# A change to a kernel

A Trainium2 kernel in Tile. Each change is traced through the code before it is run; then its result is given, and at the end why.

## The inputs

From the reference program:

~~~python
D_MODEL = 1024
BATCH = 1
SEQ = 2048
DEPTH = 1
GRID_W = 64
HEAD_DIM = 64
NA_HEADS = D_MODEL // 256
NA_WIDTH = NA_HEADS * HEAD_DIM
NA_KR_MAX = 8
NA_KC = 16
MLA_HEADS = D_MODEL // 128
MLA_NOPE = 64
MLA_ROPE = 32
MLA_V = 64
MLA_Q_RANK = 384
MLA_KV_RANK = 256
MLA_WIDTH = MLA_HEADS * MLA_V
ROPE_THETA = 10000.0
Q_BLOCK = 128
CONV_WIDTH = D_MODEL // 4
CONV_K = 3
D_MIX = NA_WIDTH + MLA_WIDTH + CONV_WIDTH
D_IN = 3 * NA_WIDTH + MLA_Q_RANK + MLA_KV_RANK + MLA_ROPE + 3 * CONV_WIDTH
OUT_GROUPS = D_MIX // HEAD_DIM
D_FF = -(-8 * D_MODEL // (3 * 256)) * 256
EPS = 1e-6
kernel_name = 'hybrid_na_mla_shortconv_encoder'
_drawn_inputs = setup_inputs
def setup_inputs(seed: int = 0) -> dict:
    key = jax.random.key(seed)
    ks = jax.random.split(key, 24)
    f32 = jnp.float32
    def dense(k, shape, fan_in, mult=1.0):
        return jax.random.normal(k, shape, f32) * (mult * fan_in ** -0.5)
    def gain(k, shape):
        return 1.0 + 0.05 * jax.random.normal(k, shape, f32)
    def small(k, shape, s):
        return s * jax.random.normal(k, shape, f32)
    L = DEPTH
    return {
        'x': jax.random.normal(ks[0], (BATCH, SEQ, D_MODEL), f32),
        'c': jax.random.normal(ks[1], (BATCH, D_MODEL), f32),
        'positions': jnp.broadcast_to(jnp.arange(SEQ, dtype=jnp.int32), (BATCH, SEQ)),
        'norm1_g': gain(ks[2], (L, D_MODEL)),
        'norm2_g': gain(ks[3], (L, D_MODEL)),
        'w_ada': dense(ks[4], (L, D_MODEL, 6 * D_MODEL), D_MODEL, 0.5),
        'b_ada': small(ks[5], (L, 6 * D_MODEL), 0.02),
        'w_in': dense(ks[6], (L, D_MODEL, D_IN), D_MODEL),
        'na_q_g': gain(ks[7], (L, HEAD_DIM)),
        'na_k_g': gain(ks[8], (L, HEAD_DIM)),
        'na_rpb': small(ks[9], (L, NA_HEADS, 2 * NA_KR_MAX - 1, 2 * NA_KC - 1), 0.05),
        'mla_q_a_g': gain(ks[10], (L, MLA_Q_RANK)),
        'mla_kv_a_g': gain(ks[11], (L, MLA_KV_RANK)),
        'mla_w_uq': dense(ks[12], (L, MLA_Q_RANK, MLA_HEADS * (MLA_NOPE + MLA_ROPE)), MLA_Q_RANK),
        'mla_w_ukv': dense(ks[13], (L, MLA_KV_RANK, MLA_HEADS * (MLA_NOPE + MLA_V)), MLA_KV_RANK),
        'mla_qn_g': gain(ks[14], (L, MLA_NOPE)),
        'mla_kn_g': gain(ks[15], (L, MLA_NOPE)),
        'mla_qr_g': gain(ks[16], (L, MLA_ROPE)),
        'mla_kr_g': gain(ks[17], (L, MLA_ROPE)),
        'conv_w': dense(ks[18], (L, CONV_K, CONV_WIDTH), CONV_K),
        'conv_b': small(ks[19], (L, CONV_WIDTH), 0.02),
        'out_norm_g': gain(ks[20], (L, D_MIX)),
        'w_out': dense(ks[21], (L, D_MIX, D_MODEL), D_MIX),
        'w_gu': dense(ks[22], (L, D_MODEL, 2 * D_FF), D_MODEL),
        'w_down': dense(ks[23], (L, D_FF, D_MODEL), D_FF),
    }
def setup_inputs(seed=0):
    import zlib
    import numpy as np
    out = dict(_drawn_inputs(seed))
    spreads = {}
    factors = {'norm1_g': 3.715,
     'norm2_g': 4.034,
     'na_q_g': 8.0,
     'na_k_g': 8.0,
     'na_rpb': 8.0,
     'mla_q_a_g': 8.0,
     'mla_kv_a_g': 5.076,
     'mla_qn_g': 8.0,
     'mla_kn_g': 8.0,
     'mla_qr_g': 8.0,
     'mla_kr_g': 8.0,
     'conv_b': 64.0,
     'out_norm_g': 4.079}
    for name, (base, spread) in spreads.items():
        noise = np.random.default_rng([zlib.crc32(name.encode()), seed]).standard_normal(out[name].shape)
        drawn = base * np.exp(spread * noise) if base else spread * noise
        out[name] = __import__('jax').numpy.asarray(drawn.astype(out[name].dtype))
    for name, factor in factors.items():
        out[name] = (out[name] * factor).astype(out[name].dtype)
    return out
~~~

## The kernel

This version passes the check below. Parts that the changes do not touch are left out, as marked.

~~~python
import math
from collections import deque
from contextlib import ExitStack
from functools import partial
import numpy as np
import concourse.bass as bass
import concourse.tile as tile
from concourse import mybir
from concourse.masks import make_identity
from concourse._compat import with_exitstack
F32 = mybir.dt.float32
F32R = mybir.dt.float32r
# ... lines 13 to 17 left out
ET = mybir.EngineType
PSUM = bass.MemoryType.PSUM
DRAM = bass.MemoryType.DRAM
P = 128
T = 2048
D = 1024
KD = D // P
CH = 512
NCH = T // CH
# ... lines 27 to 35 left out
FF = 2816
NFF = FF // P
# ... lines 38 to 55 left out
RWIN = [(0, 11), (4, 15), (12, 15), (20, 12)]
# ... lines 57 to 68 left out
def encoder_trunk(ctx: ExitStack, tc: tile.TileContext, x, cols, pos, inv, rg, ind, sel, b_ada, w_ada, w_adat, crow, w_in, w_conv3,
# ... lines 70 to 72 left out
    dma = nc.sync.dma_start
# ... lines 74 to 78 left out
    wdt = scratch([2 * FF, CH], "wdt")
# ... lines 80 to 111 left out
    with ExitStack() as c1:
# ... lines 113 to 142 left out
        def ada_load(i, f, e):
            wt = ada.tile([P, D], F32, name="wt")
            r0 = (2 * i + e) * D + f * P
            dma(wt, w_adat[r0:r0 + P])
# ... lines 147 to 156 left out
        def ada_rows(dst, c0, j):
            js = slice(j * CH, (j + 1) * CH)
            st = {}
            def load(k0):
                if k0 == 0:
                    dma(dst[:, js], b_ada[:, c0 + j * CH:c0 + (j + 1) * CH].broadcast_to([P, CH]))
                    st["acc"] = adacc.tile([P, CH], F32, name="acc")
                acc = st["acc"]
                wt = ada.tile([P, 2, CH], F32, name="wt")
                dma(wt, w_ada[k0 * P:(k0 + 2) * P, c0 + j * CH:c0 + (j + 1) * CH].rearrange("(k p) n -> p k n", p=P))
                for k in range(2):
                    ck = cact[:, k0 + k:k0 + k + 1]
                    if k0 + k == 0:
                        v.tensor_scalar(acc, wt[:, k], ck, None, ALU.mult)
                    else:
                        v.scalar_tensor_tensor(acc, wt[:, k], ck, acc, ALU.mult, ALU.add)
            def put():
                ps = bank_tp()
                pe.matmul(ps, ones_f, st["acc"], start=True, stop=True)
                v.tensor_tensor(out=dst[:, js], in0=dst[:, js], in1=ps, op=ALU.add)
            return [partial(load, k0) for k0 in range(0, KD, 2)] + [lambda: None, lambda: None, put]
# ... lines 178 to 182 left out
        def rope_tables():
# ... lines 184 to 199 left out
            v.tensor_scalar(rn, rn, MAGIC, None, ALU.subtract)
# ... lines 201 to 220 left out
        def split_w(raw, kk, n, eng=v):
# ... lines 222 to 224 left out
            eng.tensor_tensor(out=lo[:, :kk, :n], in0=raw[:, :kk, :n], in1=hi[:, :kk, :n].bitcast(F32),
                              op=ALU.subtract)
# ... lines 227 to 234 left out
        stream, loaded, split, taken = [], [], [], [0]
        def load_upto(n):
            while len(loaded) < min(n, len(stream)):
                loaded.append(load_raw(stream[len(loaded)][0]))
        def split_upto(n, eng=v):
            while len(split) < min(n, len(stream)):
                _, kk, w = stream[len(split)]
                e = g if len(split) > KD + 1 and len(split) % 2 == 0 else eng
# ... lines 243 to 249 left out
        side, slow, rare, ticks = deque(), deque(), deque(), [0]
# ... lines 251 to 261 left out
        def tok_major(ps, hT, nk, n, k, hi, lo):
            first, last = k == 0, k == nk - 1
# ... lines 264 to 266 left out
            for t in range(NTT):
                sl = slice(t * P, (t + 1) * P)
                pe.matmul(ps[t][:, :n], th[:, sl], hi, start=first, stop=False)
# ... lines 270 to 278 left out
        def proj(hT, nk, n, before=None):
# ... lines 280 to 288 left out
        def transposes(src, w):
            tp = bank_tp()
            for t in range(NTT):
                pe.transpose(out=tp[:w, t * P:(t + 1) * P], in_=src(t), identity=ident)
            return tp
        def split_scaled(tp, hi, lo, gcol, w=P):
            s.activation(hi, tp, AF.Copy, scale=gcol)
            v.scalar_tensor_tensor(lo, tp, gcol, hi.bitcast(F32), ALU.mult, ALU.subtract)
# ... lines 297 to 315 left out
        def modulate(tp, hT, f, eng, scalar=False):
# ... lines 317 to 324 left out
            eng.tensor_tensor(out=tl, in0=hf, in1=th.bitcast(F32), op=ALU.subtract)
# ... lines 326 to 374 left out
        def t_ckv(c, a, ckvT):
# ... lines 376 to 383 left out
            def flip_r():
# ... lines 385 to 388 left out
                v.tensor_tensor(out=el[:ROPE], in0=tp[:ROPE], in1=eh[:ROPE].bitcast(F32), op=ALU.subtract)
# ... lines 390 to 409 left out
        def t_nqk(c, qk):
            csl = slice(c * CH, (c + 1) * CH)
            def flip(j):
# ... lines 413 to 415 left out
                if j < 2:
# ... lines 417 to 421 left out
                    g.tensor_tensor(out=el, in0=tg, in1=eh.bitcast(F32), op=ALU.subtract)
# ... lines 423 to 438 left out
        def feat_major(ps, hT, k, hi, lo):
            first, last = k == 0, k == KD - 1
            th, tl = hT[k]
            for i in range(3):
                sl = slice(i * P, (i + 1) * P)
                pe.matmul(ps[i], hi[:, sl], th, start=first, stop=False)
# ... lines 445 to 458 left out
        def conv(c, j, ps, gc=None):
# ... lines 460 to 473 left out
            if c == NCH - 1:
# ... lines 475 to 521 left out
        def t_uq(c, a, grp):
# ... lines 523 to 532 left out
            def flip_r():
# ... lines 534 to 537 left out
                v.tensor_tensor(out=el, in0=tp, in1=eh.bitcast(F32), op=ALU.subtract)
# ... lines 539 to 562 left out
        def queue_w(parts, nk, n):
            for k0, kk in steps(nk):
                stream.append((parts(k0, kk), kk, n))
        w_cq = cols_of(w_in, 768, QR)
        for k0 in range(0, KD, 2):
            stream += [(w_cq(k0, 2), 2, QR), (w_conv(0, k0), 2, 3 * P)]
        for c in range(NCH):
# ... lines 570 to 579 left out
            if c == NCH - 1:
                queue_w(cols_of(w_ukv, CH, CH), 2, CH)
            queue_w(lambda k0, kk: w_conv(1, k0), KD, 3 * P)
            if c < NCH - 1:
# ... lines 584 to 586 left out
        with ExitStack() as c0:
            for name, n in (("tp", 1), ("mm", 7)):
                banks[name] = c0.enter_context(tc.tile_pool(name=name + "0", bufs=n, reuse_waits="tile", space=PSUM))
            with tc.manual_schedule(engines={ET.PE, ET.Activation, ET.DVE, ET.Pool, ET.SP}):
# ... lines 591 to 642 left out
        def drain():
            while side:
                tick()
        with tc.manual_schedule(engines={ET.PE, ET.SP}):
            for c in range(NCH):
                lastc = c == NCH - 1
# ... lines 649 to 654 left out
                drain()
# ... lines 656 to 664 left out
                drain()
# ... lines 666 to 669 left out
                drain()
# ... lines 671 to 673 left out
                drain()
# ... lines 675 to 694 left out
    with ExitStack() as c3:
# ... lines 696 to 716 left out
        def load_rest(h, q3):
# ... lines 718 to 721 left out
            heads[h][5] = lambda r, qc: q3[qc * len(q3) // NCH][r, qc * CH % (T // len(q3)):][:, :CH]
# ... lines 723 to 734 left out
        mla = [(h, qc) for h in range(MH) for qc in range(NCH)]
        mxs = {}
        with ExitStack() as c2:
# ... lines 738 to 756 left out
            def load_unit(r, cg):
                r0, nr = RWIN[r]
# ... lines 759 to 765 left out
                for e in range(4):
                    n = len(range(e, nr, 4))
                    dma(vt[e * wc:(e + 1) * wc, :n], rows[:, r0 + e:r0 + nr:4])
# ... lines 769 to 776 left out
            def scores(r, cg, h):
                r0, nr = RWIN[r]
# ... lines 779 to 782 left out
                for i in range(2):
                    kw = nks[i][:, h].rearrange("p (r q) -> p r q", q=GW)[:, r0:r0 + nr, c0:c0 + wc]
# ... lines 785 to 827 left out
            S1, S2 = 3, 5
            M0 = len(units) - 22
            NKA = (len(raws) - 18, len(raws) - 4)
            with tc.manual_schedule(engines={ET.SP}):
                with tc.high_priority():
                    for c in range(NCH):
# ... lines 834 to 843 left out
                for i in range(len(units) + S2):
# ... lines 845 to 859 left out
                    if 0 <= i - S1 < len(units):
                        pts[i - S1] = flip(*units[i - S1], prs.pop(i - S1))
                    w = i - S2
                    if 0 <= w < len(units) and w % 2:
                        r, cg, h = units[w]
                        values(r, cg, h // 2, (pts.pop(w - 1), pts.pop(w)))
                hds.append(mk3("hdb", 1, side="right"))
                load_head(1)
        mk = mk3
        tTa = mk4("tTa", 1)
        small = mk4("small3", 4)
        t2 = mk4("t2", 6)
        dwr = mk4("dwr", 4)
        c5 = ctx.enter_context(ExitStack())
        sqp = c5.enter_context(tc.tile_pool(name="sqp", bufs=1, reuse_waits="tile"))
        k3p = c5.enter_context(tc.tile_pool(name="k3p", bufs=1, reuse_waits="tile"))
        k3 = k3p.tile([P, T // 2], F32R, name="k3")
        for e in range(2):
            dma(k3[e * HD:e * HD + ROPE].bitcast(F32).rearrange("p (t n) -> p t n", n=P),
                krl.rearrange("p (t e n) -> p t e n", e=2, n=P)[:, :, e])
            dma(k3[e * HD + ROPE:e * HD + ROPE + 1].bitcast(F32), krh[ROPE:, :T // 2])
        q3s = tTa.tile([P, 2, T], F32R, name="q3s", tag="tl")
        load_rest(0, [q3s[:, 0]])
        acp = c5.enter_context(tc.tile_pool(name="acp", bufs=2, reuse_waits="tile"))
        pw = mk("pw", 6)
        ms = mk("ms", 1)
        mo = mk("mo", 1)
        pmi = mk("pmi", 1, space=PSUM)
        pso = mk("pso", 1, space=PSUM)
        pst = mk("pst", 2, space=PSUM)
        def tmp(dt=F32):
            return t2.tile([P, CH], dt, name="t2")
        indf = sqp.tile([P, KD * 16], F32, name="indf")
        selr = sqp.tile([48, KD * P], F32R, name="selr")
        rhl = sqp.tile([48, CH], F32R, name="rhl")
        v.memset(rhl.bitcast(F32), 0.0)
        dma(indf, ind)
        for hf in range(2):
            it = tmp()
            dma(it[:48], sel[:, hf * CH:(hf + 1) * CH])
            v.tensor_copy(selr[:, hf * CH:(hf + 1) * CH], it[:48])
        def dw_load(w, row0, k0, n, c0):
            kk = min(2, n - k0)
            raw = dwr.tile([P, 2, CH], F32, name="draw")
            dma(raw[:, :kk], w[row0 + k0 * P:row0 + (k0 + kk) * P, c0:c0 + CH].rearrange("(k p) n -> p k n", p=P))
            return raw, kk
        def wd_combos():
            hr = FF // 2
            wt = tTa.tile([P, KD, CH], F32, name="wt", tag="th")
            blocks = lambda k: [wt[:, 4 * (k % 2) + e] for e in range(4)]
            def load(k):
                for e, t in enumerate(blocks(k)):
# ... lines 912 to 926 stand in the diff
            e2 = sqp.tile([16, CH], F32, name="e2")
            g.memset(e2, EPS)
            dma(e2[4:12], s2d[:, csl])
            halves = lambda ap: ap.rearrange("(f p) n -> p f n", p=P)
            def load(f0):
                f1 = f0 + 2
                dma(mh_[:, f0:f1].bitcast(F32), halves(mixT[f0 * P:f1 * P, csl]))
            load(0)
            load(6)
            st = bank()
            raws, sqs = {}, []
            order = (0, 1, 6, 7, 2, 3, 4, 5)
            def stats():
                for e in range(4):
                    f, sq = sqs.pop(0)
                    pe.matmul(st[e * 32:e * 32 + 16], indf[:, f * 16:(f + 1) * 16], sq, start=f in order[:4],
                              stop=f in order[4:], skip_group_check=True)
            for i, f in enumerate(order):
                raw = mh_[:, f].bitcast(F32)
                raws[f] = raw
                sq = tmp()
                if c > 1:
                    g.tensor_tensor(out=sq, in0=raw, in1=raw, op=ALU.mult)
                else:
                    s.activation(sq, raw, AF.Square)
                sqs.append((f, sq))
                if i in (1, 3):
                    load(order[i + 3])
                if i % per == per - 1:
                    yield
                if i == 5:
                    stats()
            yield
            stats()
            yield
            v2 = tmp()
            for o in range(0, P, 32):
                v.scalar_tensor_tensor(v2[:16], st[o:o + 16], 1.0 / HD, v2[:16] if o else e2, ALU.mult, ALU.add)
            s.activation(e2, v2[:16], AF.Ln)
            r2 = tmp()
            s.activation(r2[:16], e2, AF.Exp, scale=-0.5)
            yield
            w2 = tmp()
            v.tensor_tensor(out=w2[:16], in0=r2[:16], in1=r2[:16], op=ALU.mult)
            v.scalar_tensor_tensor(w2[:16], w2[:16], -0.5, v2[:16], ALU.mult, ALU.mult)
            v.scalar_tensor_tensor(e2, w2[:16], 1.5, r2[:16], ALU.add, ALU.mult)
            s.activation(rhl[:16], e2, AF.Copy)
            v.tensor_tensor(out=rhl[32:], in0=e2, in1=rhl[:16].bitcast(F32), op=ALU.subtract)
            yield
            yield
            for f in range(KD):
                if f % bper == 0:
                    yield
                ps = bank()
                pe.matmul(ps, selr[:, f * P:(f + 1) * P], rhl, start=True, stop=True)
                vv = tmp()
                v.scalar_tensor_tensor(vv, raws[f], colt[:, C_ON + f:C_ON + f + 1], ps, ALU.mult, ALU.mult)
                s.activation(mh_[:, f], vv, AF.Copy)
                adders[f % 2].tensor_tensor(out=ml_[:, f], in0=vv, in1=mh_[:, f].bitcast(F32), op=ALU.subtract)
# ... lines 986 to 1016 left out
            g.tensor_tensor(out=o2, in0=o2, in1=o[:HD], op=ALU.add)
            dma(mixT[256 + h * HD:256 + (h + 1) * HD, qc * CH:(qc + 1) * CH], o2)
        def sums(u, tl, stage):
            h, qc = u
            acc = tl["acc"]
            if u == mla[-1]:
                pass
            elif stage == 0:
                g.tensor_tensor(out=acc[:, 0], in0=acc[:, 0], in1=acc[:, 1], op=ALU.add)
            elif stage == 1:
                tl["ah"] = mo.tile([P, CH], F32R, name="ah")
                s.activation(tl["ah"], acc[:, 0], AF.Copy)
            elif stage == 2:
                tl["al"] = mo.tile([P, CH], F32R, name="al")
                g.tensor_tensor(out=tl["al"], in0=acc[:, 0], in1=tl["ah"].bitcast(F32), op=ALU.subtract)
            elif stage == 3:
                tl["sp"] = pmi.tile([P, CH], F32, name="mi")
                pe.matmul(tl["sp"][:1], ones_r[:, 0:1], tl["ah"], start=True, stop=False)
                pe.matmul(tl["sp"][:1], ones_r[:, 0:1], tl["al"], start=False, stop=True)
            else:
                s2 = ms.tile([1, CH], F32, name="s2")
                s.activation(s2, tl["sp"][:1], AF.Square, scale=math.sqrt(EPS))
                dma(s2d[h:h + 1, qc * CH:(qc + 1) * CH], s2)
        def score(u, kp, st, part):
            h, qc = u
            q1, q2, k1, k2, _, q3 = heads[h]
            qsl = slice(qc * CH, (qc + 1) * CH)
            first = part == (kp % 2)
            for e in range(2):
                if part:
                    r = slice(e * HD, e * HD + ROPE + 1)
                    pe.matmul(st[:, e], k3[r, kp * P:(kp + 1) * P], q3(r, qc), start=first, stop=not first,
                              skip_group_check=True)
                else:
                    ks = slice((2 * kp + e) * P, (2 * kp + e + 1) * P)
                    pe.matmul(st[:, e], k1[:, ks], q1[:, qsl], start=first, stop=False, skip_group_check=True)
                    pe.matmul(st[:, e], k2[:, ks], q2[:, qsl], start=False, stop=not first, skip_group_check=True)
        def new_st():
            return pst.tile([P, 2, CH], F32, name="st")
        def weights(u, kp, st, tl):
            p = pw.tile([P, 2, CH], F32, name="p32")
            s.activation(p, st, AF.Exp, scale=SC)
            tl["p"][kp] = p
        def add_sums(kp, tl):
            acc, p = tl["acc"], tl["p"]
            if kp:
                a = p[0] if kp == 1 else acc
                g.tensor_tensor(out=acc[:, 0], in0=a[:, 0], in1=p[kp][:, 0], op=ALU.add)
                v.tensor_tensor(out=acc[:, 1], in0=a[:, 1], in1=p[kp][:, 1], op=ALU.add)
        for u in mla[:2]:
            put_max(u, gather_max(u))
        state = {}
# ... lines 1069 to 1075 stand in the diff
                tail = ui >= len(mla) - 2
                prev = mla[ui - 1] if ui else None
                nxt = mla[ui + 2] if u and ui + 2 < len(mla) else None
                if u:
                    h, qc = u
                    if kp == 0:
                        state[u] = dict(p={}, op=None, acc=acp.tile([P, 2, CH], F32, name="acc"))
                        if nxt:
                            mxs[nxt] = new_max()
                    if kp == 4 and qc == 0 and 0 < h < MH - 1:
                        load_head(h + 1)
                    tl = state[u]
                    if kp == 4 and qc == 0 and h < MH - 1:
                        load_rest(h + 1, [q3s[:, (h + 1) % 2]] if h + 1 < MH - 1 else
                                  [dwr.tile([P, 2 * CH], F32R, name="q3", tag="draw") for _ in range(2)])
                    sts = [new_st()]
                    score(u, kp, sts[0], 0)
                    if n == 20:
                        s.preload_act_table_set("natural_log_exp_and_others")
                    if nxt:
                        max_step(*nxt, kp, mxs[nxt])
                    score(u, kp, sts[0], 1)
                    weights(u, kp, sts[0], tl)
                    sts.append(new_st())
                    score(u, kp + 1, sts[1], 1)
                if n and n - 2 < nslots:
                    add_sums((n - 1) % NP, state[mla[(n - 1) // NP]])
                if tail and u:
                    next(side, None)
                if n and n - 2 < nslots:
                    pu, pk = mla[(n - 2) // NP], (n - 2) % NP
                    ptl = state[pu]
                    if pk == 0:
                        ptl["op"] = pso.tile([P, CH], F32, name="op")
                    pv(pu, pk, ptl)
                    pv(pu, pk + 1, ptl)
                    if pk == NP - 2:
                        finish(pu, ptl)
                if u:
                    if nxt:
                        max_step(*nxt, kp + 1, mxs[nxt])
                    add_sums(kp, tl)
                    score(u, kp + 1, sts[1], 0)
                    weights(u, kp + 1, sts[1], tl)
                    if kp == 0 and ui + 1 < len(mla) and mla[ui + 1] in mxs:
                        m4 = gather_max(mla[ui + 1])
                    if kp == 2 and m4 is not None:
                        put_max(mla[ui + 1], m4)
                        m4 = None
                if n >= 16 and kp >= 4:
                    next(combos, None)
                if prev and kp == 4:
                    join(prev, state[prev])
                if prev:
                    for stage, at in enumerate((0, 2, 2, 4, 4)):
                        if kp == at:
# ... lines 1132 to 1149 left out
    egp = c5.enter_context(tc.tile_pool(name="egp", bufs=2, reuse_waits="tile"))
    PAIRS = NCH // 2
    KH = KD // 2
    NK = NFF // 2
# ... lines 1154 to 1164 left out
    stream, loaded, units, done = [], list(pre), [], []
    def item(raws, load, prep, n):
        stream.append((raws, load, prep))
        units.extend((len(stream) - 1, e) for e in range(n))
    def unit_split(raw, e):
# ... lines 1170 to 1172 left out
        v.tensor_tensor(out=w[:, 1], in0=raw[:, e], in1=w[:, 0].bitcast(F32), op=ALU.subtract)
        return w
    ORDER = ("B11", "T2", "B21", "T3", "T1", "T4", "B22")
    LEFT = ("A11", "S2", "A12", "S3", "S1", "A22", "S4")
# ... lines 1177 to 1181 left out
                c0 = u * FF + (j * NK + f) * P
                dma(raw[:, :, j * P:(j + 1) * P],
                    w_gu[kh * KH * P:(kh + 1) * KH * P, c0:c0 + P].rearrange("(k p) n -> p k n", p=P))
            raws.append(raw)
        return {"raw": raws}
    def gate_prep(st, e):
        r0, r1 = st["raw"]
        blocks = {"B11": r0[:, :, :P], "B12": r0[:, :, P:], "B21": r1[:, :, :P], "B22": r1[:, :, P:]}
        name = ORDER[e]
        def comb(out, a, b, op):
            t = t2.tile([P, KH, P], F32, name="t2")
            g.tensor_tensor(out=t, in0=a, in1=b, op=op)
            st[out] = t
        if name == "T2":
            comb("T1", blocks["B12"], blocks["B11"], ALU.subtract)
            comb("T2", blocks["B22"], st["T1"], ALU.subtract)
        elif name == "T3":
            comb("T3", blocks["B22"], blocks["B12"], ALU.subtract)
        elif name == "T4":
            comb("T4", blocks["B21"], st["T2"], ALU.subtract)
        src = blocks.get(name)
        if src is None:
            src = st[name]
        w = wsp.tile([P, 2, KH, P], F32R, name="whl")
        s.activation(w[:, 0], src, AF.Copy)
        v.tensor_tensor(out=w[:, 1], in0=src, in1=w[:, 0].bitcast(F32), op=ALU.subtract)
        return w
    def down_rows(name):
        if name[0] == "B":
            return w_down, (int(name[1]) - 1) * NK * P, (int(name[2]) - 1) * CH
        return wdt, (int(name[1]) - 1) * NK * P, 0
    act_row = lambda p, op: (p * 7 + LEFT.index(op)) * NK * P
    for c in range(NCH):
        for half in range(2):
            for k0 in range(0, KD, 2):
                item(1, partial(dw_load, w_out, 0, k0, KD, half * CH), unit_split, 2)
    for p in range(PAIRS):
        for f in range(NK):
            if f or p:
                for u in range(2):
                    item(2, partial(gate_load, f, u), gate_prep, 7)
            else:
                for u in range(2):
                    item(2, partial(gate_load, f, u), gate_prep, 0)
                i = len(stream) - 2
                units.extend((i + u, e) for es in (range(3), range(3, 7)) for u in range(2) for e in es)
        for op, name in zip(LEFT, ORDER):
            w, r0, c0 = down_rows(name)
            for k0 in range(0, NK, 2):
                item(1, partial(dw_load, actd, act_row(p, op), k0, NK, 0), unit_split, 0)
                item(1, partial(dw_load, w, r0, k0, NK, c0), unit_split, 0)
# ... lines 1233 to 1244 stand in the diff
            j += 1
        while len(loaded) < min(j, len(stream)):
            loaded.append(stream[len(loaded)][1]())
        while len(done) < min(i + 4, len(units)):
            k, e = units[len(done)]
            if k >= len(loaded):
                break
            done.append(stream[k][2](loaded[k], e))
        return done[i]
    def step(side, n=1):
        for _ in range(n):
            for gen in side:
                next(gen, None)
    def drain(side):
        for gen in side:
            for _ in gen:
                pass
    def three(ps, th, tl, wh, wl, first, last):
        pe.matmul(ps, th, wh, start=first, stop=False, skip_group_check=True)
        pe.matmul(ps, th, wl, start=False, stop=False, skip_group_check=True)
        pe.matmul(ps, tl, wh, start=False, stop=last, skip_group_check=True)
    pending = []
    def stores():
        while pending:
            dma(*pending.pop(0))
    def tokens(c, t):
        return slice(c * CH + t * P, c * CH + (t + 1) * P)
    def last_sums(acc, u):
        yield
        sp = bank()
        for e in range(2):
            pe.matmul(sp[:1], ones_f[:, 0:1], acc[:, e], start=e == 0, stop=e == 1)
        t = tmp()
        s.activation(t[:1], sp[:1], AF.Square, scale=math.sqrt(EPS))
        dma(s2d[u[0]:u[0] + 1, u[1] * CH:(u[1] + 1) * CH], t[:1])
    def out_proj(c, lhs, side, x1=None):
        for half in range(2):
            hs = slice(half * CH, (half + 1) * CH)
            ps = [bank() for _ in range(NTT)]
            xs = []
            for k in range(KD):
                w = unit_next()
                if k == 2:
                    stores()
                if k == 3:
                    for t in range(NTT):
                        xx = xsp.tile([P, CH], F32, name="xs") if x1 is None else x1[:, t, hs]
                        dma(xx, x[tokens(c, t), hs])
                        xs.append(xx)
                th, tl = lhs[k]
                for t in range(NTT):
                    sl = slice(t * P, (t + 1) * P)
# ... lines 1297 to 1303 stand in the diff
                    s.activation(eg, xs[t], AF.Square, accum_out=ss2[:, t, half:half + 1])
                pending.append((x1d[tokens(c, t), hs], xs[t]))
        drain(side)
    def norm2(x1, h):
        yield
        ss = small.tile([P, NTT, 2], F32, name="ss3")
        for t in range(NTT):
            for hf in range(2):
                s.activation(tmp(), x1[:, t, hf * CH:(hf + 1) * CH], AF.Square, accum_out=ss[:, t, hf:hf + 1])
            if t % 2:
                yield
        s1 = small.tile([P, NTT], F32, name="s13")
        v.reduce_sum(s1, ss, axis=AX.X)
        rs = small.tile([P, NTT], F32, name="rs3")
        rstd(rs, s1, NTT, 1.0 / D)
        yield
        for t in range(NTT):
            v.tensor_scalar(x1[:, t], x1[:, t], rs[:, t:t + 1], None, ALU.mult)
        yield
        yield
        for f in range(KD):
            yield
            tp = bank()
            for t in range(NTT):
                pe.transpose(out=tp[:, t * P:(t + 1) * P], in_=x1[:, t, f * P:(f + 1) * P], identity=ident)
            s.activation(h[:, f], tp, AF.Identity, scale=a2[:, f:f + 1], bias=b2[:, f:f + 1])
    def norm2_later():
        s1 = small.tile([P, NTT], F32, name="s12", bufs=1)
        v.reduce_sum(s1, ss2, axis=AX.X)
        rstd(rs2, s1, NTT, 1.0 / D)
        def load(i, half):
            xa = n2.tile([P, CH], F32, name="xa")
            dma(xa, x1d[tokens(2, i), half * CH:(half + 1) * CH])
            return xa
        def flip(i, half, xa):
            tp = bank()
            for j in range(KH):
                pe.transpose(out=tp[:, j * P:(j + 1) * P], in_=xa[:, j * P:(j + 1) * P], identity=ident)
            h = n2.tile([P, KH, P], F32, name="h2")
            for j in range(KH):
                f = half * KH + j
                s.activation(h[:, j], tp[:, j * P:(j + 1) * P], AF.Identity, scale=a2[:, f:f + 1], bias=b2[:, f:f + 1])
            return h
        for i in range(2 * NTT):
            if i < NTT:
                rs = rs2[:, i:i + 1]
            else:
                ss = small.tile([P, 2], F32, name="ss4")
                rs = small.tile([P, 1], F32, name="rs4")
                for half in range(2):
                    xa = load(i, half)
                    yield
                    s.activation(bank(), xa, AF.Square, accum_out=ss[:, half:half + 1])
                s1 = small.tile([P, 1], F32, name="s14")
                v.tensor_tensor(out=s1, in0=ss[:, 0:1], in1=ss[:, 1:2], op=ALU.add)
                rstd(rs, s1, 1, 1.0 / D)
                yield
            for half in range(2):
                xa = load(i, half)
                yield
                v.tensor_scalar(xa, xa, rs, None, ALU.mult)
                if i < NTT:
                    yield
                h = flip(i, half, xa)
                yield
                dma(h2d[half * CH:(half + 1) * CH, tokens(2, i)].rearrange("(j p) n -> p j n", p=P), h)
    PLACE = {"A11": "th", "S2": "tl", "A12": "q1", "S3": "m0", "S1": "m1", "A22": "q0", "S4": "q2"}
    def block(name):
        return blk.tile([P, KD, CH], F32, name=name)
    def hi_lo(S, op):
        if op not in S:
# ... lines 1375 to 1384 stand in the diff
            put(S, "A12", k, h0[:, KH + k])
            yield
            t = tmp()
            g.tensor_tensor(out=t, in0=h1[:, k], in1=h1[:, KH + k], op=ALU.add)
            g.tensor_tensor(out=t, in0=t, in1=h0[:, k], op=ALU.subtract)
            put(S, "S2", k, t)
            s4.append(ev.tile([P, CH], F32, name="ev"))
            g.tensor_tensor(out=s4[k], in0=h0[:, KH + k], in1=t, op=ALU.subtract)
            yield
    def first_late(S, s4, h0, h1):
        for k in range(KH):
            t = tmp()
            (g if k % 2 else v).tensor_tensor(out=t, in0=h0[:, k], in1=h1[:, k], op=ALU.subtract)
            put(S, "S3", k, t)
            yield
        a22 = []
        for k in range(KH):
            t = tmp()
            (g if k % 2 else v).tensor_tensor(out=t, in0=h1[:, k], in1=h1[:, KH + k], op=ALU.add)
            put(S, "S1", k, t)
            t = xsp.tile([P, CH], F32, name="xs")
            s.activation(t, h1[:, KH + k], AF.Copy)
            a22.append(t)
            yield
        for k in range(KH):
            put(S, "A22", k, a22[k])
            if k % 2:
                yield
        for k in range(KH):
            put(S, "S4", k, s4[k])
            if k % 2:
                yield
    def operands(p, S):
        for k in range(KH):
            a = []
            for i in range(2):
                for j in range(2):
                    t = tmp()
                    f, c = j * KH + k, 2 * p + i
                    dma(t, h2d[f * P:(f + 1) * P, c * CH:(c + 1) * CH])
                    a.append(t)
# ... lines 1426 to 1450 stand in the diff
            for k in range(KH):
                th, tl = d[:, 0, k], d[:, 1, k]
                pe.matmul(ps, w[:, 0, k], th, start=first and k == 0, stop=False, skip_group_check=True)
                pe.matmul(ps, w[:, 0, k], tl, start=False, stop=False, skip_group_check=True)
# ... lines 1455 to 1478 stand in the diff
        after(1, 1, u3)
        prod(b, "A22", False)
        v.tensor_tensor(out=p1, in0=p1, in1=b, op=ALU.add)
        after(1, 0, p1)
        step(side)
        prod(c, "S4", False)
        v.tensor_tensor(out=u2, in0=u2, in1=c, op=ALU.add)
        after(0, 1, u2)
    def gate_up(p, f, S, side):
        gates, outs = {}, {}
        def gate(i, j, t):
            if (i, j) == (0, 0):
                gates[i, j] = ev.tile([P, CH], F32, name="ev")
            else:
                gates[i, j] = t
            s.activation(gates[i, j], t, AF.Silu)
        def up(i, j, t):
# ... lines 1496 to 1506 stand in the diff
        for _ in sets[1]:
            pass
        a11, a12, a21, a22 = outs[0, 0], outs[0, 1], outs[1, 0], outs[1, 1]
        def out(op, t):
            r0 = act_row(p, op) + f * P
            pending.append((actd[r0:r0 + P, :], t))
        def comb(op, x0, x1, kind, eng):
            t = xsp.tile([P, CH], F32, name="xs")
            eng.tensor_tensor(out=t, in0=x0, in1=x1, op=kind)
            out(op, t)
            return t
        out("A11", a11)
        out("A22", a22)
        comb("S3", a11, a21, ALU.subtract, v)
        t = comb("S1", a21, a22, ALU.add, g)
        t = comb("S2", t, a11, ALU.subtract, v)
        out("A12", a12)
        comb("S4", a12, t, ALU.subtract, v)
    def down(p, side):
        pool = {n: [dnp.tile([P, CH], F32, name=f"{n}{t}") for t in range(NTT)] for n in ("p1", "u2", "u3")}
        p1, u2, u3 = pool["p1"], pool["u2"], pool["u3"]
        four = lambda: [bank() for _ in range(NTT)]
        xs = []
        jobs = deque()
        def prod(ps, first, at=None, end=False):
            for k in range(NK):
                if jobs and k:
                    jobs.popleft()()
                a, w = unit_next(), unit_next()
                if end and k == NK - 2:
                    held = a, w
                    continue
                ks = ((k - 1, *held), (k, a, w)) if end and k == NK - 1 else ((k, a, w),)
                for t in range(NTT):
# ... lines 1541 to 1547 stand in the diff
                    for t in range(NTT):
                        xx = xsp.tile([P, CH], F32, name="xs")
                        dma(xx, x1d[tokens(2 * p + i, t), j * CH:(j + 1) * CH])
                        xs.append(xx)
                        if (i, j) == (0, 1):
                            v.tensor_tensor(out=u2[t], in0=u2[t], in1=g2b[:, CH:], op=ALU.mult)
                            g.tensor_tensor(out=xx, in0=xx, in1=u2[t], op=ALU.add)
                step(side)
        def put_out(t, i, j, e, src, eng):
            v.tensor_tensor(out=e[t], in0=src[t], in1=g2b[:, j * CH:(j + 1) * CH], op=ALU.mult)
            xx = xs.pop(0)
            eng.tensor_tensor(out=xx, in0=xx, in1=e[t], op=ALU.add)
            pending.append((out[tokens(2 * p + i, t), j * CH:(j + 1) * CH], xx))
        def leave(dst, x0, ps, i=None, j=None):
            def one(t):
                v.tensor_tensor(out=dst[t], in0=x0[t], in1=ps[t], op=ALU.add)
                if i is not None:
                    put_out(t, i, j, dst, dst, g)
            jobs.extend(partial(one, t) for t in range(NTT))
        last = p == PAIRS - 1
        a = four()
        prod(a, True)
        for t in range(NTT):
            s.activation(p1[t], a[t], AF.Copy)
        b = four()
        prod(b, True)
        leave(u2, p1, b)
        prod(a, False, (0, 0))
        jobs.extend(partial(put_out, t, 0, 0, u3, a, g) for t in range(NTT))
        prod(b, False)
        leave(u3, p1, b)
        c = four()
        prod(c, True, (1, 1))
        leave(u3, u3, c, 1, 1)
        prod(b, False, (1, 0))
        leave(p1, p1, b, 1, 0)
        prod(c, False, (0, 1), last)
        for t in range(NTT):
            put_out(t, 0, 1, u2, c, v if last and t % 2 else g)
        drain(side)
    with tc.manual_schedule(engines={ET.PE, ET.SP}):
        mTs = {0: mT}
        def mix(c):
            mTs[c] = []
            alloc = lambda n: (tTa if c % 2 == 0 else blk).tile([P, KD, CH], F32R, name=n if c % 2 == 0 else f"m{'hl'.index(n[1])}")
            return mix_in(c, alloc, bank, mTs[c], (v, g), 2, 2)
        S = {}
        x1a = block("q0").rearrange("p (t h) n -> p t (h n)", h=2)
        out_proj(0, mTs[0], [last_sums(last_acc, mla[-1]), mix(1)], x1a)
        x1b = block("q1").rearrange("p (t h) n -> p t (h n)", h=2)
        h0 = block("q2")
        out_proj(1, mTs[1], [norm2(x1a, h0), mix(2)], x1b)
        h1 = block("q0")
# ... lines 1601 to 1603 left out
        for p in range(PAIRS):
            with ExitStack() as cg:
                ev = cg.enter_context(tc.tile_pool(name=f"ev{p}", bufs=10, reuse_waits="tile"))
                side, early = [], []
                if p == 0:
                    n2 = cg.enter_context(tc.tile_pool(name="n2", bufs=1, reuse_waits="tile"))
                    out_proj(3, mTs[3], [first_early(S, s4, h0, h1)])
                    side, early = [norm2_later()], [first_late(S, s4, h0, h1)]
                for f in range(NK):
                    gate_up(p, f, S, early if f + p == 0 else side)
                drain(side)
            with ExitStack() as cd:
                dnp = cd.enter_context(tc.tile_pool(name=f"dn{p}", bufs=1, reuse_waits="tile"))
                S = {}
                down(p, [] if p == PAIRS - 1 else [operands(p + 1, S)])
                stores()
# ... lines 1620 to 1622 left out
def _bias_tables(rpb):
    rows = T // GW
    outs = []
    for rc in range(3):
        rgi = (0, 1, 3)[rc]
        for cc in range(3):
            cgi = (0, 1, 3)[cc]
            r0, nr = RWIN[rgi]
# ... lines 1631 to 1633 left out
            rk = np.arange(nr)[None, None, :, None] + r0
# ... lines 1635 to 1693 left out
~~~

## The check

Each version is built for the chip and then run in the instruction-level simulator with its race detector on. The run must end, and the outputs must be finite and agree with the reference within bounds. A version can fail by a data race, a semaphore race, a deadlock, NaN or inf, wrong values, a read of memory that it has not written, or a refusal by the build. The simulator fills memory that was never written with NaN and refuses most reads of bytes that still belong to an earlier tile. Tile gives a tile its slot at its first write; tiles of one tag take their slots in the order in which the code first writes them, while other ready work may be reordered; a deadlock over slots is found when the kernel is built.

## Change 1, to the kernel above

~~~diff
--- before.py
+++ after.py
@@ -912,15 +912,20 @@
                     r0 = (e // 2) * hr + k * P
                     dma(t, w_down[r0:r0 + P, (e % 2) * CH:(e % 2 + 1) * CH])
             load(0)
+            late = None
             for k in range(NFF // 2):
-                if k + 1 < NFF // 2:
-                    load(k + 1)
                 b11, b12, b21, b22 = blocks(k)
                 for i, (o, x0, x1) in enumerate(((b11, b12, b11), (b12, b22, b12), (b22, b22, b11), (b21, b21, b22))):
                     yield
+                    if late:
+                        dma(*late)
+                    if i == 1 and k + 1 < NFF // 2:
+                        load(k + 1)
                     g.tensor_tensor(out=o, in0=x0, in1=x1, op=ALU.subtract)
                     r0 = (0, 2, 1, 3)[i] * hr + k * P
-                    dma(wdt[r0:r0 + P, :], o)
+                    late = wdt[r0:r0 + P, :], o
+            yield
+            dma(*late)
         def mix_in(c, pool, bank, res, adders, per, bper):
             csl = slice(c * CH, (c + 1) * CH)
             mh_, ml_ = pool("th"), pool("tl")
@@ -1069,7 +1074,7 @@
         combos = wd_combos()
         m4 = None
         nslots = len(mla) * NP
-        with tc.manual_schedule(engines={ET.PE, ET.Activation, ET.DVE, ET.Pool}):
+        with tc.manual_schedule(engines={ET.PE, ET.Activation, ET.DVE, ET.Pool, ET.SP}):
             for n in range(0, nslots + 6, 2):
                 ui, kp = n // NP, n % NP
                 u = mla[ui] if n < nslots else None
@@ -1233,12 +1238,11 @@
                 i = len(stream)
                 units.extend((i - 2 + k, e) for e in range(min(2, NK - k0)) for k in range(2))
     taken = [0]
-    AHEAD = 3
     def unit_next():
         i = taken[0]
         taken[0] += 1
         li = units[i][0]
-        room = AHEAD
+        room = 5 if stream[li][0] == 1 else 3
         j = li + 1
         while j < len(stream) and room >= stream[j][0]:
             room -= stream[j][0]
@@ -1297,7 +1301,7 @@
                     three(ps[t], th[:, sl], tl[:, sl], w[:, 0], w[:, 1], k == 0, k == KD - 1)
                 step(side)
             for t in range(NTT):
-                eg = tmp() if c == NCH - 1 else egp.tile([P, CH], F32, name="eg")
+                eg = n2.tile([P, CH], F32, name=("xa", "h2")[t % 2]) if c == NCH - 1 else egp.tile([P, CH], F32, name="eg")
                 v.tensor_tensor(out=eg, in0=ps[t], in1=g1b[:, hs], op=ALU.mult)
                 g.tensor_tensor(out=xs[t], in0=xs[t], in1=eg, op=ALU.add)
                 if c == 2:
@@ -1375,10 +1379,10 @@
             name = PLACE[op]
             S[op] = (tTa if name in ("th", "tl") else blk).tile([P, 2, KH, CH], F32R, name=name)
         return S[op]
-    def put(S, op, k, src):
+    def put(S, op, k, src, eng=v):
         d = hi_lo(S, op)
         s.activation(d[:, 0, k], src, AF.Copy)
-        v.tensor_tensor(out=d[:, 1, k], in0=src, in1=d[:, 0, k].bitcast(F32), op=ALU.subtract)
+        eng.tensor_tensor(out=d[:, 1, k], in0=src, in1=d[:, 0, k].bitcast(F32), op=ALU.subtract)
     def first_early(S, s4, h0, h1):
         for k in range(KH):
             put(S, "A11", k, h0[:, k])
@@ -1426,25 +1430,25 @@
             a11, a12, a21, a22 = a
             for _ in range(4):
                 yield
-            put(S, "A11", k, a11)
-            put(S, "A12", k, a12)
+            put(S, "A11", k, a11, g)
+            put(S, "A12", k, a12, g)
             yield
-            put(S, "A22", k, a22)
+            put(S, "A22", k, a22, g)
             g.tensor_tensor(out=a22, in0=a21, in1=a22, op=ALU.add)
             yield
-            put(S, "S1", k, a22)
+            put(S, "S1", k, a22, g)
             g.tensor_tensor(out=a21, in0=a11, in1=a21, op=ALU.subtract)
             yield
-            put(S, "S3", k, a21)
+            put(S, "S3", k, a21, g)
             g.tensor_tensor(out=a22, in0=a22, in1=a11, op=ALU.subtract)
             yield
-            put(S, "S2", k, a22)
+            put(S, "S2", k, a22, g)
             g.tensor_tensor(out=a12, in0=a12, in1=a22, op=ALU.subtract)
             yield
-            put(S, "S4", k, a12)
+            put(S, "S4", k, a12, g)
             for _ in range(4):
                 yield
-    def gate_set(S, after, side, lead):
+    def gate_set(S, after, side, lead=(0, 1, 0)):
         def prod(ps, op, first):
             w = unit_next()
             d = hi_lo(S, op)
@@ -1455,24 +1459,22 @@
                 pe.matmul(ps, w[:, 1, k], th, start=False, stop=k == KH - 1, skip_group_check=True)
         a = bank()
         prod(a, "A11", True)
-        if lead:
-            step(side, 2)
         p1 = ev.tile([P, CH], F32, name="ev")
         s.activation(p1, a, AF.Copy)
+        step(side, lead[0])
         b = bank()
         prod(b, "S2", True)
         u2 = ev.tile([P, CH], F32, name="ev")
         v.tensor_tensor(out=u2, in0=p1, in1=b, op=ALU.add)
-        step(side, 2 if lead else 1)
+        step(side, lead[1])
         prod(a, "A12", False)
         after(0, 0, a)
-        if lead:
-            step(side, 2)
+        step(side, lead[2])
         yield
         prod(b, "S3", False)
         u3 = ev.tile([P, CH], F32, name="ev")
         v.tensor_tensor(out=u3, in0=p1, in1=b, op=ALU.add)
-        step(side)
+        step(side, lead[3] if len(lead) > 3 else 1)
         c = bank()
         prod(c, "S1", True)
         v.tensor_tensor(out=u3, in0=u3, in1=c, op=ALU.add)
@@ -1496,11 +1498,13 @@
             sg = gates[i, j]
             (v if (i, j) == (0, 0) else g).tensor_tensor(out=sg, in0=sg, in1=t, op=ALU.mult)
             outs[i, j] = sg
-        sets = [gate_set(S, gate, side, f + p == 0), gate_set(S, up, side, f + p == 0)]
         if f + p == 0:
+            sets = [gate_set(S, gate, side, (1, 1, 1, 9)), gate_set(S, up, side, (1, 2, 2))]
             next(sets[0])
             next(sets[1])
-            drain(early)
+            step(side, 2)
+        else:
+            sets = [gate_set(S, gate, side), gate_set(S, up, side)]
         for _ in sets[0]:
             pass
         stores()
@@ -1541,7 +1545,7 @@
                     sl = slice(t * P, (t + 1) * P)
                     for kk, a, w in ks:
                         three(ps[t], a[:, 0, sl], a[:, 1, sl], w[:, 0], w[:, 1], first and kk == 0, kk == NK - 1)
-                if k == (1 if first and not at else 6):
+                if k == (4 if first and not at else 6):
                     stores()
                 if k == 8 and at:
                     i, j = at
~~~

### Trace

1. Hunks in order.
   - `wd_combos` (`tTa` tag `th`, DRAM `wdt`): each store is held one trip in `late`, and `load(k + 1)` moves to trip `i == 1`.
   - The attention loop's `manual_schedule` gains `ET.SP`.
   - `unit_next`: `AHEAD = 3` becomes `room = 5` for items of one raw tile, else 3 (tag `draw`, `dwr` with 4 buffers).
   - `out_proj(3)`: `eg` comes from `n2` tags `xa`/`h2` instead of `tmp()`.
   - `put` gains `eng`; `operands` passes `g`.
   - `gate_set` takes a `lead` tuple; `gate_up` steps `early` instead of draining it.
   - `down`: the `stores()` of a first product moves from `k == 1` to `k == 4`.

2. `wd_combos`. Is a block overwritten before its late store? With k = 0 the outputs are b11, b12, b22, b21, each written once, and later trips only read them. At k = 1, i = 0 issues the store of k = 0's b21. At i = 1 the store of k = 1's b11 goes out, then `load(2)` refills set 0, whose four stores already stand earlier in the code. After k = 10 the extra `yield` lets the last `dma(*late)` out. That makes 45 yields, so 46 calls. With NP = 8 and 32 units, `n >= 16 and kp >= 4` gives two calls per unit from ui = 2, so call 46 falls in ui = 24, well before the tail. Closed.

3. SP in program order during attention. Does a load stand ahead of the last reads of the data it replaces? `load_head(h + 1)` and `load_rest` are at kp = 4 of qc = 0, while the previous unit's last `pv` (pk = 6) is emitted at kp = 0 of that unit. The printed readers therefore precede them. Lines 986 to 1016 and 1132 to 1149 are left out; nothing printed forms a cycle.

4. `eg` from `n2`. `n2` is bound under `p == 0` before `out_proj(3, ...)`. An `h2` tile is [P, KH, P], 4*128 = 512 floats, the same size as [P, CH]. `norm2_later` starts afterwards, so its tiles follow in the tag. Closed.

5. `put` on `g`. Its operands are `tmp()` tiles and `d`, all SBUF; the Trainium skill's bar on GpSimd touching PSUM is not met. `src` is read by both the copy and the subtract before `g` rewrites it. Closed.

6. `gate_set` with `early`. Are the S3, S1, A22 and S4 operands written before their products? `first_late` yields 4 + 4 + 2 + 2 = 12 times. `next(sets[0])` takes 1+1+1 = 3 steps, `next(sets[1])` takes 1+2+2 = 5, and `step(side, 2)` brings 10. S3 is complete after 4 and S1 after 8. After the S3 product `lead[3]` = 9 gives 19, past the end, so A22 and S4 stand before their products. In `ev`, four `s4`, two p1, two u2, one gate and one u3 make 10 of 10 buffers; the nine steps then release the `s4` tiles before the next u3. Closed.

7. `room = 5`. Up to 6 raw tiles are named for 4 `draw` buffers. Does SP wait for ever? In `out_proj` at k = 2 (first unit of item 1), loads go out up to item 6. Item 6 needs item 2's buffer, freed by the splits of units 4 and 5. Those splits run off SP and their own load is already issued. The xs loads queue behind, but only the half's evictions need them. The pool size for `w` is not printed; no cycle appears.

8. Prefetch against DRAM stores. Gate outputs reach `actd` through `pending`. In `gate_up` the order is `for _ in sets[0]: pass`, `stores()`, `for _ in sets[1]`, then `out("A11", a11)` and the others. The rows of f = 10 (NK = 11) are therefore still pending when the last `gate_up` returns. `drain(side)` does not call `stores()`, and `down` begins. Which load reads those rows, and is it emitted before the store?

9. For each op the stream holds pairs (actd item, weight item) at k0 = 0, 2, 4, 6, 8, 10. Numbered within A11, they are items 0,1 / 2,3 / 4,5 / 6,7 / 8,9 / 10,11. Units go e outer, k inner, so trip k of `prod` takes units 2k and 2k+1, on items 2*(k//2) and 2*(k//2)+1.
   - k = 0, second unit: li = 1, j runs from 2 to 7, so loads go through item 6.
   - k = 2 and 3, second unit: li = 3, loads through item 8.
   - k = 4, first unit: li = 4, loads through item 9.
   - k = 4, second unit: li = 5, j starts at 6 and `room` goes 5, 4, 3, 2, 1, 0, ending at j = 11. Item 10 is loaded.

10. Item 10 is `dw_load(actd, act_row(p, "A11"), 10, 11, 0)`. `kk` = min(2, 1) = 1, so it reads rows r0 + 1280 to r0 + 1408. The pending A11 store has `r0 = act_row(p, op) + f * P` with f = 10, the same 128 rows. Both unit calls stand at the head of the trip (`a, w = unit_next(), unit_next()`), while `stores()` follows the matmul loop of that trip. At k = 4 the load is thus emitted first and the store after it.

11. Does anything restore the order? The old code had `stores()` at k = 1, where li = 1 with 3 ahead reached item 4 only. For the new code `prod(a, True)` has `first` true and `at` None, so the store trip is 4. `jobs` is empty in the first product, and `out_proj`, the other caller, is past. Tile takes dependencies from emission order, so the store must wait for the load, and SP issues in that order as well. No race arises; the load is simply ahead of the data on every schedule.

12. What is in the rows? `act_row` gives each p and op its own 1408 rows, and the printed writers of `actd` are only these stores. For p = 0 the A11 rows of f = 10 are never written before. The DRAM scratch there holds the simulator's NaN fill. The DMA carries it into a `draw` tile, `unit_split` passes it on as hi and lo, and the k = 10 matmuls put it in `a`, then `p1`, the `u2`/`u3` sums and the outputs.

13. Weighing. The possible slot wait of step 7 shows no cycle, and the unseen lines of step 3 leave only a small doubt about a build deadlock. The early load of item 10 is certain. The reference to unwritten DRAM would show as NaN in the first down product of pair 0; a report as an unwritten read is the near alternative. The forecast is a failure by NaN.

Verdict before the run: it produces NaN or inf (chance of passing: 4 in 100).

### Result

The version produced NaN or inf.

~~~text
NonfiniteError: actd_13852 has 65536 nan elements, 100%
~~~

## Trying a fix

Steps 8 to 12 found this. The message's `actd` is the scratch that the load of item 10 reads, and its 65536 NaN elements are 128 rows by 512, the unwritten A11 rows of f = 10. The repair must place `stores()` before trip 4, whose second unit call emits that load.

~~~diff
--- before.py
+++ after.py
@@ -1546,5 +1546,5 @@
                     for kk, a, w in ks:
                         three(ps[t], a[:, 0, sl], a[:, 1, sl], w[:, 0], w[:, 1], first and kk == 0, kk == NK - 1)
-                if k == (4 if first and not at else 6):
+                if k == (3 if first and not at else 6):
                     stores()
                 if k == 8 and at:
~~~

At trip 3 the second unit call has li = 3 and `room` = 5, so loads end at item 8, rows of f = 8 and 9, already stored. The pending rows go out before trip 4. The other operands are read later. The store now stands behind fewer loads than in the version that was built, so a new slot deadlock is unlikely. What remains is a second fault hidden by the NaN, in the reordered gate steps or later sums. Chance of passing: 90 in 100.

The patched version passed the check.

The pass confirms that the pending stores now precede the load of item 10; the patched version was not run on a chip. The patch cures the fault and gives up one trip of the later `stores()`. The cause's "must place `stores()` before trip 4" is too strict: the head of trip 4, ahead of `a, w = unit_next(), unit_next()`, would also do, and so would a `room` of 4 with the store left at k = 4, since the loads at trip 4 would then end at item 9. The other hunks passed together, so none is proven alone.

## Why change 1 failed

The deciding rule is Tile's: it orders conflicting accesses as the code emits them, so a load emitted before a store to the same rows keeps the old contents. A chip would be harmed too (not run): it would load stale DRAM bytes into the product. Before change 1, `AHEAD = 3` with `stores()` at k = 1 protected these lines, since the prefetch had then reached item 4 at most.

The trace in hindsight. The forecast was right, and by the true cause. Steps 8 to 10 decided it and hold when recounted.

Step 11 has a false phrase: "`out_proj`, the other caller, is past". `gate_up` and the block after `down` call `stores()` as well. The finding is unaffected, since neither call falls between the append and the load.

Steps 12 and 13 let the NaN travel on into the first down product. The message names the scratch itself, so the fault was reported at the source of the load.

Step 3 rested on left-out lines, and step 7 on an unprinted pool size. The patched version passed with those hunks unchanged, which settles both doubts for the check.

To carry over. When a prefetch distance or a deferred store is moved, compute for the trip of the store the farthest item the prefetch has already loaded, and check that no such item reads rows still waiting in the deferred list.
